# A change to a kernel

A Trainium2 kernel in Tile. Each change is traced through the code before it is run; then its result is given, and at the end why.

## The inputs

From the reference program:

~~~python
D_MODEL = 1024
BATCH = 1
SEQ = 256
DEPTH = 2
MLA_HEADS = 16
MLA_Q_RANK = 384
MLA_KV_RANK = 256
MLA_NOPE = 64
MLA_ROPE = 32
MLA_QK = MLA_NOPE + MLA_ROPE
MLA_V = 64
ROPE_THETA = 10000.0
Q_BLOCK = 128
GLA_HEADS = 4
GLA_DK = D_MODEL // 2 // GLA_HEADS
GLA_DV = D_MODEL // GLA_HEADS
GLA_GATE_RANK = 16
GLA_TAU = 16.0
GLA_CHUNK = 64
PEER_HEADS = 8
PEER_NKEYS = 128
PEER_EXPERTS = PEER_NKEYS * PEER_NKEYS
PEER_QDIM = 128
PEER_HALF = PEER_QDIM // 2
PEER_TOPK = 16
PEER_BLOCK = 128
NORM_EPS = 1e-6
N_MLA = (DEPTH + 1) // 2
N_GLA = DEPTH // 2
DEPTH_2 = 1
CHUNK = 64
D_CONV = 1024
CONV_WIDTH = 3
HEAD_DIM = 64
N_HEADS = 16
D_ATT = N_HEADS * HEAD_DIM
N_GROUPS = 4
EXPERTS_PER_GROUP = 8
N_EXPERTS = N_GROUPS * EXPERTS_PER_GROUP
TOP_K = 2
D_EXPERT = 512
MOE_BLOCK = 256
EPS = 1e-6
SPLITS = (D_CONV, D_CONV, D_CONV, D_ATT, D_ATT, D_ATT, N_HEADS, D_MODEL, D_MODEL)
D_IN_PROJ = sum(SPLITS)
_drawn_inputs = setup_inputs
def setup_inputs(seed=0):
    out = dict(first_inputs(seed))
    for name, value in second_inputs(seed + 1).items():
        if name != "x":
            out[name + "_2"] = value
    return out
def setup_inputs(seed=0):
    import zlib
    import numpy as np
    out = dict(_drawn_inputs(seed))
    spreads = {}
    factors = {'gla_b_g': 3.02, 'conv_b_2': 4.092, 'norm_final_g_2': 2.881}
    for name, (base, spread) in spreads.items():
        noise = np.random.default_rng([zlib.crc32(name.encode()), seed]).standard_normal(out[name].shape)
        drawn = base * np.exp(spread * noise) if base else spread * noise
        out[name] = __import__('jax').numpy.asarray(drawn.astype(out[name].dtype))
    for name, factor in factors.items():
        out[name] = (out[name] * factor).astype(out[name].dtype)
    return out
~~~

## The kernel

This version passes the check below. Parts that the changes do not touch are left out, as marked.

~~~python
import itertools
import math
from contextlib import ExitStack, contextmanager
import numpy as np
import concourse.bass as bass
import concourse.tile as tile
from concourse import mybir
FT = mybir.dt.float32
FR = mybir.dt.float32r
BF = mybir.dt.bfloat16
I32 = mybir.dt.int32
U32 = mybir.dt.uint32
AF = mybir.ActivationFunctionType
OP = mybir.AluOpType
# ... lines 15 to 20 left out
for _n, _k in (("qk_g", 2), ("b_g", 4), ("g_on", 2), ("conv_w", 24), ("conv_b", 8), ("b_forget", 1), ("fin", 8)):
    _col(_n, _k)
NCOLS = sum(v[1] for v in COLS.values())
def _chunks(v):
    return np.ascontiguousarray(v.reshape(-1, 128).T)
def _pack_units(u):
    n = u.shape[0]
    if n % 2:
        u = np.concatenate([u, np.zeros((1,) + u.shape[1:], u.dtype)])
    u = u.reshape(-1, 2, 128, 512).transpose(0, 2, 1, 3)
    return np.ascontiguousarray(u).reshape(-1, 128, 1024)
def pack_tok(w):
    k, n = w.shape
    u = w.reshape(k // 128, 128, n // 512, 512).transpose(2, 0, 1, 3)
    return _pack_units(u.reshape(-1, 128, 512))
def pack_T(w):
    k, n = w.shape
    a = w.reshape(k // 128, 128, n // 128, 128).transpose(2, 1, 0, 3)
    return np.ascontiguousarray(a).reshape(n // 128, 128, k)
def pack_inputs(I):
    o = {}
    o["x"] = np.ascontiguousarray(I["x"].reshape(2, 128, 1024))
    o["pos"] = np.ascontiguousarray(I["positions"].reshape(2, 128).T)
    cols = np.zeros((128, NCOLS), np.float32)
# ... lines 45 to 47 left out
    gq, gk = I["mla_g_qn"][0], I["mla_g_kn"][0]
    put("qk_g", np.stack([np.concatenate([a[:64], np.ones(32, a.dtype)]) for a in (gq, gk)], 1))
    put("b_g", _chunks(I["gla_b_g"][0]))
    put("g_on", _chunks(I["gla_g_on"][0]))
    put("conv_w", np.concatenate([_chunks(I["conv_w_2"][i]) for i in range(3)], 1))
    put("conv_b", _chunks(I["conv_b_2"]))
    put("fin", _chunks(I["norm_final_g_2"]))
    put("b_forget", np.tile(I["b_forget_2"], 6).reshape(96, 1))
    o["cols"] = cols
    o["rows"] = np.ascontiguousarray(np.stack([I["attn_norm_g"][0], I["ffn_norm_g"][0], I["attn_norm_g"][1],
                                               I["ffn_norm_g"][1], I["norm_mix_g_2"], I["norm_ffn_g_2"]]))
    o["qn"] = np.concatenate([gq[64:], gk[64:]])
    o["lat_g"] = np.concatenate([I["mla_g_q_lat"][0], I["mla_g_kv_lat"][0]])
    o["w_down"] = np.ascontiguousarray(I["mla_w_down"][0].reshape(8, 128, 672))
    uq = I["mla_w_uq"][0].reshape(3, 128, 6, 256).transpose(2, 1, 0, 3)
    o["w_uq"] = np.ascontiguousarray(uq).reshape(6, 128, 768)
    kv = I["mla_w_ukv"][0].reshape(256, 16, 2, 64).transpose(0, 2, 1, 3).reshape(256, 2048)
    o["w_ukv"] = pack_tok(kv)
    o["mla_wo"] = pack_tok(I["mla_w_o"][0])
    for l in range(2):
        o[f"pq{l}"] = pack_T(I["peer_w_query"][l])
        sk = np.zeros((128, 256), np.float32)
        sk[0:64, 0:128] = I["peer_sub_keys"][l, 0].T
        sk[64:128, 128:256] = I["peer_sub_keys"][l, 1].T
        o[f"sk{l}"] = sk
        o[f"puv{l}"] = np.concatenate([I["peer_u"][l], I["peer_v"][l]], 1)
    g = I["gla_w_in"][0]
    o["gla_w"] = pack_tok(g[:, :3072])
    o["gla_gl"] = np.ascontiguousarray(g[:, 3072:].reshape(8, 128, 16).transpose(1, 0, 2)).reshape(128, 128)
    o["gla_g2"] = np.ascontiguousarray(I["gla_w_g2"][0])
    o["gla_wo"] = pack_tok(I["gla_w_o"][0])
    w = I["w_in_2"]
    conv = np.stack([pack_T(w[:, s:s + 1024]) for s in (2048, 1024, 0)], 1)
    o["mx_conv"] = np.ascontiguousarray(conv).reshape(24, 128, 1024)
    qk = np.stack([pack_T(w[:, s:s + 1024]) for s in (3072, 4096)], 1)
    o["mx_qk"] = np.ascontiguousarray(qk).reshape(16, 128, 1024)
    o["mx_v"] = pack_tok(w[:, 5120:6144])
    f = w[:, 6144:6160].reshape(8, 128, 16).transpose(1, 0, 2)
    o["mx_f"] = np.ascontiguousarray(np.tile(f, (1, 1, 6))).reshape(128, 768)
    for n, a, b in (("conv", w[:, 6160:7184], I["w_conv_out_2"]), ("att", w[:, 7184:8208], I["w_att_out_2"])):
        g = np.stack([pack_T(a), pack_T(b)], 1)
        o[f"mx_g{n}"] = np.ascontiguousarray(g).reshape(16, 128, 1024)
    o["mx_out"] = pack_tok(I["w_out_2"])
    r = np.concatenate([I["w_router_expert_2"].transpose(1, 0, 2).reshape(1024, 32), I["w_router_group_2"]], 1)
# ... lines 92 to 98 stand in the diff
        self.tc, self.engine, self.last = tc, engine, None
    def __getattr__(self, name):
        f = getattr(self.engine, name)
        def g(*a, **k):
            r = f(*a, **k)
            if self.last is not None:
                self.tc.add_manual_dep(r.ins, self.last, mybir.DependencyInfo(
                    mybir.DependencyClass.NoSync, mybir.DependencyReason.DATA), reason="in order")
            self.last = r.ins.name
            return r
        return g
class K:
    def __init__(self, tc, ins, es):
        self.tc, self.nc, self.i = tc, tc.nc, ins
        nc = self.nc
        self.cp = es.enter_context(tc.tile_pool(name="cp", bufs=1))
        self.pp = es.enter_context(tc.tile_pool(name="pp", bufs=1))
        cp = self.cp
        self.h = self.pp.tile([128, 2, 1024], FT, name="h", tag="h")
        self.cols = cp.tile([128, NCOLS], FT, name="cols")
        self.iota = cp.tile([128, 128], FT, name="iota")
        nc.gpsimd.iota(self.iota, pattern=[[1, 128]], base=0, channel_multiplier=0,
                       allow_small_or_imprecise_dtypes=True)
        self.diag = cp.tile([128, 128], FT, name="diag")
        nc.gpsimd.iota(self.diag, pattern=[[1, 128]], base=0, channel_multiplier=-1,
                       allow_small_or_imprecise_dtypes=True)
        self.mhalf = cp.tile([128, 1], FT, name="mhalf")
        nc.gpsimd.memset(self.mhalf, -0.5)
        self.ident = cp.tile([128, 128], FT, name="ident")
        nc.vector.tensor_scalar(self.ident, self.diag, 0.0, None, op0=OP.is_equal)
        self.flip = 0
        self.ssq = {}
        self.psum = es.enter_context(tc.tile_pool(name="banks", bufs=1, space=PSUM, reuse_waits="tile"))
        self.ahead = []
        self.NQ, self.NG, self.LEAD, self.LATE, self.BG = 2, 10, 13, 36, 1.0
        self.xb = {}
        self.MP, self.G1, self.G2, self.G3, self.G4, self.BK = 34, 0, 4, 2, 1, 3
        self.CP, self.QS, self.KS = 0, 1, 0
# ... lines 137 to 143 stand in the diff
        self.nc.vector.tensor_copy(self.iota4, self.iota[:, :, None].to_broadcast([128, 128, 4]))
    def consts(self):
        self.nc.sync.dma_start(self.cols, self.i["cols"])
    def col(self, name, j=0, p=128):
        s, n = COLS[name]
        return self.cols[:p, s + j:s + j + 1]
    def ps(self, tag="ps"):
        tag = tag if tag in self.banks else ("tp" if tag == "ps" else "ps")
        k = self.banks[tag].pop(0)
        self.banks[tag].append(k)
        return self.bank(k)
    def bank(self, k):
        return self.psum.tile([128, 512], FT, name="ps", tag=f"bank{k}", bufs=1)
    def keep_h(self):
        self.h = self.pp.tile([128, 2, 1024], FT, name="h", tag="h")
        for b in range(2):
            for n in range(2):
                self.nc.gpsimd.tensor_copy(self.h[:, b, n * 512:n * 512 + 1], self.x[1][:, 7, 255:256].bitcast(FT))
                self.copy(self.h[:, b, n * 512:(n + 1) * 512], self.y[b][n])
    def residual(self, banks):
        out = []
        for b, k in banks:
            p = self.bank(k)
            n = len(out) % 2
            self.nc.tensor.matmul(p, self.ident, self.h[:, b, n * 512:(n + 1) * 512], start=True, stop=False,
                                  skip_group_check=True)
            out.append(p)
# ... lines 171 to 173 left out
    def rings(self, name):
        return self.tc.tile_pool(name=name, bufs=1, reuse_waits="tile")
    def experts_pool(self):
        return self.tc.tile_pool(name="we", bufs=1, reuse_waits="tile")
# ... lines 178 to 189 left out
    def phase(self, name, **banks):
        self.banks = {k: list(v) for k, v in banks.items()}
        with self.tc.tile_pool(name=name, bufs=1, reuse_waits="tile") as mp:
# ... lines 193 to 201 left out
    def copy(self, out, src):
        self.flip ^= 1
        if self.flip:
            self.nc.scalar.activation(out, src, AF.Copy)
        else:
            self.nc.vector.tensor_copy(out, src)
    def split(self, src, n=512, pool=False):
# ... lines 209 to 211 left out
        nc.scalar.activation(H[:, :n], src, AF.Copy)
# ... lines 213 to 215 left out
    def split_to(self, H, L, src, scale=None):
        nc = self.nc
        if scale is None:
            nc.scalar.activation(H, src, AF.Copy)
            nc.vector.tensor_tensor(L, src, H.bitcast(FT), op=OP.subtract)
        else:
            nc.scalar.activation(H, src, AF.Copy, scale=scale)
            nc.vector.scalar_tensor_tensor(L, src, scale, H.bitcast(FT), op0=OP.mult, op1=OP.subtract)
# ... lines 224 to 228 left out
    def mm3(self, out, aH, aL, bH, bL, start, stop, **kw):
        mm = self.nc.tensor.matmul
        mm(out, aH, bH, start=start, stop=False, **kw)
        mm(out, aL, bH, start=False, stop=False, **kw)
        mm(out, aH, bL, start=False, stop=stop, **kw)
# ... lines 234 to 237 left out
    def square(self, b, n, src):
        if n == 0:
            self.ssq[b] = self.pp.tile([128, 4], FT, name="st", tag="st", bufs=4)
        j = self.junk = self.pp.tile([128, 512], BF, name="junk", tag="junk")
        self.nc.scalar.activation(j, src, AF.Square, scale=1.0 / 32, accum_out=self.ssq[b][:, n:n + 1])
# ... lines 243 to 246 left out
    def normed(self, b, xn=None, src=None):
        nc = self.nc
        xn = self.raw("xn") if xn is None else xn
# ... lines 250 to 253 left out
        st = self.ssq.pop(b)
        nc.vector.tensor_scalar(st[:, 2:3], st[:, 0:1], st[:, 1:2], 1e-6, op0=OP.add, op1=OP.add)
        nc.gpsimd.tensor_tensor(st[:, 3:4], st[:, 2:3], self.mhalf, op=OP.pow)
        for n in range(2):
            s = slice(n * 512, (n + 1) * 512)
            nc.vector.scalar_tensor_tensor(xn[:, s], src[n], st[:, 3:4], self.grow[:, s], op0=OP.mult, op1=OP.mult)
        return xn
    def warm(self, p, src, n, lhs=None):
        if lhs is None:
            lhs = self.iota4.rearrange("p a b -> p (a b)")[:, 0:128] if src.dtype == BF else self.ident
        out = p[:lhs.shape[-1], :int(np.prod(src.shape[1:]))]
        if len(src.shape) == 3:
            out = out.rearrange("p (a b) -> p a b", a=src.shape[1])
        for _ in range(n):
            self.nc.tensor.matmul(out, lhs, src, start=True, stop=True, skip_group_check=True)
# ... lines 269 to 271 left out
    def norm_b(self, b, xn=None, tags=("ps", "ps"), warm=0):
        xn = self.normed(b, xn)
        self.xb[b] = self.x_tile(b)
        self.tok_T(xn, None, *self.xb[b], None, tags, warm)
    def norm_T(self, tags, src=None, bufs=(None, None), first=False):
        xH = self.lp.tile([128, 8, 256], FR, name="xH", tag="xH")
        xL = self.lp.tile([128, 8, 256], FR, name="xL", tag="xL")
        for b in range(2):
            xn = self.normed(b, bufs[b], src and src[b])
            self.tok_T(xn, b, xH, xL, None, tags[b], self.WN if b and not first else 0)
        self.x = xH, xL
    def proj_tok(self, xH, xL, nk, src, n, evac, it=None, gain=None):
        it = it or self.units(src)
        for j in range(n // 512):
            add = gain is not None
            ps = [self.y[b][j] for b in range(2)] if add else [self.acc(), self.acc()]
            last = add and j == n // 512 - 1
            kept = []
            for c in range(nk):
                if last and c == nk - 4:
                    self.load_gain(*gain)
                kept.append((c, next(it)))
                if last and nk - 4 <= c < nk - 1:
                    continue
                for b in range(2):
                    s = slice(b * 128, (b + 1) * 128)
                    for k, (wH, wL) in kept:
                        self.mm3(ps[b], xH[:, k, s], xL[:, k, s], wH, wL, k == 0 and not add, k == nk - 1,
                                 skip_group_check=add)
# ... lines 301 to 303 left out
    def proj_T(self, xH, xL, src, n, evac, it=None):
        it = it or self.units(src)
        for j in range(n // 128):
            p = self.ps()
            for c in range(8):
                if c % 4 == 0:
                    wH, wL = next(it)
                s = slice((c % 4) * 128, (c % 4 + 1) * 128)
# ... lines 312 to 315 left out
    def causal(self, pool):
        nc = self.nc
        m = pool.tile([128, 384], BF, name="cmask")
# ... lines 319 to 322 left out
    def attention(self, pool, mask, scores, v, scale, oH, oL, qs=None, between=None, lent=None):
        nc = self.nc
        parts = ((0, slice(0, 128)), (1, slice(128, 384)))
        probs = {}
        lent = lent or [pool.tile([128, 4, 384], FT, name=n) for n in ("sm", "pr")]
        def front(hp):
            for hd in (2 * hp, 2 * hp + 1):
# ... lines 330 to 333 left out
                for k, s in parts:
                    nc.vector.tensor_tensor_reduce(sm[:, s], p[:, s], mask[:, s], 1.0, -3.0e38, op0=OP.add,
                                                   op1=OP.max, accum_out=mx[:, k:k + 1])
                if qs is None:
                    nc.vector.tensor_scalar(mx[:, 2:4], mx[:, 0:2], -scale, None, op0=OP.mult)
                    sc = (scale, scale)
# ... lines 340 to 343 left out
                for k, s in parts:
                    nc.scalar.activation(pr[:, s], sm[:, s], AF.Exp, bias=mx[:, 2 + k:3 + k], scale=sc[k],
                                         accum_out=mx[:, 4 + k:5 + k])
# ... lines 347 to 350 left out
        def back(hp):
            po = self.ps("po")
            for e in range(2):
                hd = 2 * hp + e
                pr = probs.pop(hd)
                pt = self.ps("tp")
                for k in range(3):
                    nc.tensor.transpose(pt[:, k * 128:(k + 1) * 128], pr[:, k * 128:(k + 1) * 128], self.ident)
                pT = pool.tile([128, 384], FT, name="pT", bufs=3)
                self.copy(pT, pt[:, :384])
                o = po[e * 64:(e + 1) * 64, :]
                nc.tensor.matmul(o[:, 0:256], v(0, hd), pT[:, 0:256], start=True, stop=False, skip_group_check=True)
                nc.tensor.matmul(o[:, 128:256], v(1, hd), pT[:, 256:384], start=False, stop=True,
                                 skip_group_check=True)
# ... lines 365 to 372 left out
    def mla(self):
        nc, tc = self.nc, self.tc
        with self.phase("mla", acc=(0, 1), tp=(2, 3), sc=(4, 5), po=(6, 7)) as mp:
# ... lines 376 to 381 left out
            self.norm_T((("tp", "tp"), ("po", "po")),
                        [[self.h[:, b, n * 512:(n + 1) * 512] for n in range(2)] for b in range(2)], nb, first=True)
# ... lines 384 to 390 left out
            cuts = (slice(0, 384), slice(384, 672))
            kept = []
            for c in range(8):
# ... lines 394 to 399 left out
                kept.append((c, [self.split(r[:, w], w.stop - w.start) for w in cuts]))
                if c == 6:
                    continue
                for b in range(2):
                    s = slice(b * 128, (b + 1) * 128)
# ... lines 405 to 413 left out
            fr = np.float32(10000.0) ** (-np.arange(16, dtype=np.float32) / np.float32(16))
# ... lines 415 to 425 left out
            c2 = float(np.float32(np.round((2 * math.pi - c1) * 2 ** 22) / 2 ** 22))
            c3 = float(2 * math.pi - c1 - c2)
            for cc in (c1, c2, c3):
                nc.vector.tensor_scalar(tu, tr, cc, None, op0=OP.mult)
# ... lines 430 to 453 left out
            st = mp.tile([128, 2, 5], FT, name="lst")
            junk = mp.tile([128, 384], BF, name="junk")
# ... lines 456 to 461 left out
            for b in range(2):
                a0, a1 = acc[b][0][:, :384], acc[b][1][:, :256]
                nc.scalar.activation(junk[:, :256], a1, AF.Square, scale=1.0 / 16, accum_out=st[:, b, 1:2])
                nc.scalar.activation(junk, a0, AF.Square, scale=384.0 ** -0.5, accum_out=st[:, b, 0:1])
                nc.vector.tensor_scalar(st[:, b, 2:4], st[:, b, 0:2], 1e-6, None, op0=OP.add)
                nc.gpsimd.tensor_tensor(st[:, b, 2:4], st[:, b, 2:4], self.mhalf.to_broadcast([128, 2]), op=OP.pow)
# ... lines 468 to 496 left out
            def kv_proj(t, ev, tag, pool):
                r = self.load(self.i["w_ukv"][t])
                ws = [self.split(r[:, c * 512:(c + 1) * 512], pool=pool) for c in range(2)]
# ... lines 500 to 527 left out
            def q_proj(g, pc, tag, pool):
# ... lines 529 to 531 left out
                ws = [(w[0][:, a:a + 256], w[1][:, a:a + 256]) for w, a in ((wa, 0), (wa, 256), (wb, 0))]
# ... lines 533 to 555 left out
            qk, first = {}, {}
# ... lines 557 to 620 left out
    def experts(self):
        nc, tc = self.nc, self.tc
        mm = nc.tensor.matmul
        y = self.y
        with self.phase("peer", ps=(6, 7), pq=(2, 3)) as mp:
# ... lines 626 to 639 left out
            def query(l, b, h):
# ... lines 641 to 647 left out
                ws = [next(it), next(it)]
# ... lines 649 to 732 left out
            def meet(l, b, idx, gate):
# ... lines 734 to 748 left out
                for k, g in enumerate(got):
# ... lines 750 to 752 left out
                    for n in range(2):
                        mm(y[b][n], d, g[:, 1, n * 512:(n + 1) * 512], start=False, stop=left[l, b] == 0,
                           skip_group_check=True)
# ... lines 756 to 762 left out
            for l in range(2):
                for b in range(2):
                    left[l, b] = 128
                    first = [[0], [1]] if l == b == 0 else [[0, 1]]
# ... lines 767 to 769 left out
            starts = np.concatenate([[0], np.cumsum([16 * len(hs) for _, _, hs in groups])])
            ends = [max(int(t) - self.LEAD, 4 * j) for j, t in enumerate(starts)]
            plan = []
            for j in range(1, len(groups)):
# ... lines 774 to 776 left out
                plan.append((begin, ends[j], parts, groups[j]))
            for _ in prepare(*groups[0]):
                pass
            behind, step, due, slot = None, None, 0, 0
            for j, (l, b, hs) in enumerate(groups):
# ... lines 782 to 784 left out
                for _ in dots(batches):
                    slot += 1
                    if behind is not None:
                        pace += self.BG
                        while behind is not None and (done < pace or slot >= until):
                            done += 1
                            if next(behind, 0) == 0:
                                behind = None
                    while plan and slot >= plan[0][0]:
# ... lines 794 to 797 left out
                        while due < n and slot < end:
                            next(step, None)
# ... lines 800 to 802 left out
                        for _ in step:
                            pass
                        plan.pop(0)
                        step = None
            nb = [mp.tile([128, 2, 1024], FT, name="g", bufs=self.NG).rearrange("p a b -> p (a b)")[:, :1024]
                  for _ in range(3)]
            self.load_gain(4, nb[2])
            self.norm_T((("ps", "ps"), ("pq", "pq")), y, nb)
    def gla(self, mp, b, S):
        nc = self.nc
        mm = nc.tensor.matmul
# ... lines 814 to 816 left out
        some = lambda name: new(name, 4, 128, tag="ga", bufs=6)
# ... lines 818 to 826 left out
        for c in range(8):
            s = slice(c * 16, (c + 1) * 16)
            self.mm3(p[:16, :128], glH[:, s], glL[:, s], xH[:, c, :], xL[:, c, :], c == 0, c == 7)
        glT = new("glT", 128)[:16, :]
        nc.scalar.activation(glT, p[:16, :128], AF.Copy)
# ... lines 832 to 834 left out
        for h in range(4):
            mm(p[:, h * 128:(h + 1) * 128], g2[:, h * 128:(h + 1) * 128], glT, start=True, stop=True)
        for h in range(4):
            nc.vector.tensor_scalar(z[:, h, :], p[:, h * 128:(h + 1) * 128], self.col("b_g", h), None, op0=OP.add)
# ... lines 839 to 852 left out
        nc.scalar.activation(eb, bc, AF.Exp, scale=1.0 / 16)
        nc.scalar.activation(en, bc, AF.Exp, scale=-1.0 / 16)
        nc.scalar.activation(ed, z, AF.Exp, scale=1.0 / 16)
        yield 1
        it = self.units(self.i["gla_w"])
        def proj(out):
            for c in range(8):
                wH, wL = next(it)
                self.mm3(out, xH[:, c, :], xL[:, c, :], wH, wL, c == 0, c == 7)
                yield 1
        def turned(name):
# ... lines 864 to 866 left out
            nc.scalar.activation(t.rearrange("p h t -> p (h t)"), p, AF.Copy)
            p = self.ps()
            for h in range(4):
                nc.tensor.transpose(p[:, h * 128:(h + 1) * 128], t[:, h, :], self.ident)
# ... lines 871 to 882 left out
        for h in range(4):
            nc.tensor.transpose(p[:, h * 128:(h + 1) * 128], kd[:, h, :], self.ident)
        nc.scalar.activation(kdt.rearrange("p h t -> p (h t)"), p, AF.Copy)
# ... lines 886 to 892 left out
        for h in range(4):
            mm(p[:, h * 128:(h + 1) * 128], ki[:, h, :], qd[:, h, :], start=True, stop=True)
# ... lines 895 to 898 left out
        for j in range(4):
            p = self.ps()
            yield from proj(p)
            s = slice((j % 2) * 512, (j % 2 + 1) * 512)
            nc.scalar.activation((v, r)[j // 2][:, s], p, AF.Silu if j > 1 else AF.Copy)
        for h in range(4):
            hv = slice(h * 256, (h + 1) * 256)
            for c in range(2 if b == 0 else 1):
                rw = slice(c * 64, (c + 1) * 64)
                p = self.ps()
                mm(p[:, :256], kdt[rw, h, :], v[rw, hv], start=True, stop=True)
# ... lines 910 to 919 left out
            mm(p[:, :256], att[:, h, :], v[:, hv], start=True, stop=False, skip_group_check=True)
            for c in range(2):
                if b or c:
                    rw = slice(c * 64, (c + 1) * 64)
                    mm(p[rw, :256], qd[:, h, rw], self.S_of(S, h, 2 * b + c - 1), start=False, stop=True,
                       skip_group_check=True)
            st = new("gst", 2, bufs=4)
            junk = new("junk", 256)
            nc.scalar.activation(junk, p[:, :256], AF.Square, accum_out=st[:, 0:1])
            self.rstd1(st[:, 1:2], st[:, 0:1], 256)
            nc.vector.scalar_tensor_tensor(r[:, hv], p[:, :256], st[:, 1:2], r[:, hv], op0=OP.mult, op1=OP.mult)
            yield 1
        oH, oL = self.x_tile(b, "o")
        self.tok_T(r, None, oH, oL, lambda c: self.col("g_on", c % 2))
        yield 1
        it = self.units(self.i["gla_wo"])
        for n in range(2):
            for c in range(8):
                wH, wL = next(it)
                self.mm3(y[n], oH[:, c, :], oL[:, c, :], wH, wL, False, c == 7, skip_group_check=True)
# ... lines 940 to 947 left out
    def tok_T(self, src, b, H, L, scale, tags=("ps", "ps"), warm=0):
        nc = self.nc
        s = slice(None) if b is None else slice(b * 128, (b + 1) * 128)
        for g in range(2):
            p = self.ps(tags[g])
            if g == 0:
                self.warm(p, self.junk, warm)
            for c in range(4):
                nc.tensor.transpose(p[:, c * 128:(c + 1) * 128], src[:, (4 * g + c) * 128:(4 * g + c + 1) * 128],
                                    self.ident)
            if scale is None:
                self.split_to(H[:, 4 * g:4 * g + 4, s], L[:, 4 * g:4 * g + 4, s], p.rearrange("p (c t) -> p c t", c=4))
            else:
                for c in range(4):
                    self.split_to(H[:, 4 * g + c, s], L[:, 4 * g + c, s], p[:, c * 128:(c + 1) * 128],
                                  scale(4 * g + c))
# ... lines 964 to 970 left out
    def mixer(self):
        nc, tc = self.nc, self.tc
        with self.phase("mix", ps=(2, 3, 6), sc=(4, 5), tp=(7,), po=(0, 1)) as mp:
# ... lines 974 to 978 left out
            for c in range(8):
                fH, fL = fs[c // 4]
                s = slice((c % 4) * 96, (c % 4 + 1) * 96)
# ... lines 982 to 986 left out
            nc.vector.tensor_scalar(f, p[:96, :256], self.col("b_forget", 0, 96), None, op0=OP.add)
# ... lines 988 to 993 left out
            id6 = self.ident[:96, 0:96].rearrange("p (g h) -> p g h", g=6)
# ... lines 995 to 999 left out
            part = small("part", BF)
            qa, ka = lent("qa", "zp"), lent("ka", "ac")
            qc, kc = small("qc", BF), small("kc", BF)
# ... lines 1003 to 1013 left out
            self.proj_tok(xH, xL, 8, self.i["mx_v"], 1024,
                          lambda j, b, p: self.copy(v[:, b, j * 512:(j + 1) * 512], p))
# ... lines 1016 to 1019 left out
            def scores(hd, p):
                r = slice((hd % 2) * 64, (hd % 2 + 1) * 64)
                qT, kT = keep["q"], keep["k"]
                qb = mp.tile([96, 256], BF, name="qb", bufs=2)
                nc.vector.tensor_scalar(qb, qc, E[:, hd:hd + 1], None, op0=OP.mult)
                mm = nc.tensor.matmul
                mm(p[:, 0:128], qb[:, 0:128], kc[:, 0:128], start=True, stop=False)
                mm(p[:, 0:128], qT[r, 0:128], kT[r, 0:128], start=False, stop=True)
                mm(p[:, 128:384], qb[:, 128:256], kc, start=True, stop=False)
                mm(p[:, 128:384], qT[r, 128:256], kT[r, :], start=False, stop=True)
            def ev_qk(i, p):
                j, k = divmod(i, 2)
                t = mp.tile([128, 256], FT, name="qk", bufs=5)
                nc.scalar.activation(t, p, AF.Copy, scale=1.0 if k else 0.125)
# ... lines 1034 to 1045 left out
            def ev_conv(i, p):
                j, k = divmod(i, 3)
                if k == 0:
                    cu = mp.tile([128, 256], FT, name="cu", bufs=2)
                    nc.scalar.activation(cu, p, AF.Copy)
                    keep["cu"] = cu
                elif k == 1:
# ... lines 1053 to 1056 left out
                    nc.vector.tensor_scalar(ac, zp[:, 0:256], self.col("conv_w", j), self.col("conv_b", j),
                                            op0=OP.mult, op1=OP.add)
                    for t in (1, 2):
                        nc.vector.scalar_tensor_tensor(ac, zp[:, t:t + 256], self.col("conv_w", 8 * t + j), ac,
# ... lines 1061 to 1070 left out
            def ev_gate(_, p):
# ... lines 1072 to 1074 left out
            for j in range(8):
                self.proj_T(xH, xL, None, 128, ev_gate, it)
                self.proj_T(ycH, ycL, None, 128,
                            lambda _, p: nc.vector.tensor_tensor(mc[:, j, :], p, keep["g"], op=OP.mult), it)
                self.prefetch(mc[:, j, 0:1], 1)
            mH = mp.tile([128, 8, 256], FR, name="mH", tag="ycH")
            mL = mp.tile([128, 8, 256], FR, name="mL", tag="ycL")
            it = self.units(self.i["mx_gatt"])
            def ev_m(j):
                def f(_, p):
                    t = mp.tile([128, 256], FT, name="m", tag="cu", bufs=2)
                    nc.vector.tensor_tensor(t, p, keep["g"], op=OP.mult)
                    nc.vector.tensor_tensor(t, t, mc[:, j, :], op=OP.add)
                    self.split_to(mH[:, j, :], mL[:, j, :], t)
                return f
            for j in range(8):
                self.proj_T(xH, xL, None, 128, ev_gate, it)
# ... lines 1092 to 1102 stand in the diff
                return
            wt = self.wp.tile([128, 1024], FT, name="we", bufs=self.W1)
            self.nc.gpsimd.tensor_copy(wt[:, 0:1], after.bitcast(FT))
            self.nc.sync.dma_start(wt, self.expert_src(len(self.ahead)))
            self.ahead.append(wt)
    def moe(self, out):
        nc, tc = self.nc, self.tc
        y = self.y
        with self.phase("moe", ps=(2, 3, 6, 7)) as mp:
            rw = self.load(self.i["router"], 288)
            lg = mp.tile([128, 2, 40], FT, name="lg")
            nc.gpsimd.memset(lg[:, :, 36:40], -3.0e38)
            tri = mp.tile([128, 128], BF, name="tri")
            nc.gpsimd.tensor_scalar(tri, self.diag, 0.0, None, op0=OP.is_gt)
            ones = mp.tile([128, 128], BF, name="ones")
            nc.gpsimd.memset(ones, 1.0)
            xn = mp.tile([128, 2, 1024], FT, name="xnk")
            xT = mp.tile([128, 8, 256], FT, name="xT")
            xgs = xT.rearrange("p c t -> p (c t)").rearrange("p (k c t) -> p k c t", k=2, c=8)
            mm = nc.tensor.matmul
            for b in range(2):
                self.normed(b, xn[:, b, :])
                for g in range(2):
                    p = self.ps()
                    for c in range(4):
                        nc.tensor.transpose(p[:, c * 128:(c + 1) * 128],
                                            xn[:, b, (4 * g + c) * 128:(4 * g + c + 1) * 128], self.ident)
                    self.copy(xT[:, 4 * g:4 * g + 4, b * 128:(b + 1) * 128], p.rearrange("p (c t) -> p c t", c=4))
                p = self.ps()
                for c in range(8):
                    mm(p[:, :36], xT[:, c, b * 128:(b + 1) * 128], rw[:, c * 36:(c + 1) * 36], start=c == 0, stop=c == 7)
# ... lines 1134 to 1149 left out
            nc.vector.tensor_tensor(oh, self.iota[:, None, 0:4].to_broadcast([128, 2, 4]),
                                    group.to_broadcast([128, 2, 4]), op=OP.is_equal)
# ... lines 1152 to 1158 left out
            M = mp.tile([128, 2, 32], BF, name="M")
            Mk = mp.tile([128, 2, 2, 32], FT, name="Mk")
            for k in range(2):
                for b in range(2):
                    nc.vector.tensor_scalar(Mk[:, k, b], self.iota[:, 0:32], ex[:, b, k:k + 1], None, op0=OP.is_equal)
# ... lines 1164 to 1166 left out
            mm(p[:, 0:64], tri, Mf, start=True, stop=False, skip_group_check=True)
            mm(p[:, 32:64], ones, M[:, 0], start=False, stop=True, skip_group_check=True)
            mm(p[:, 64:96], ones, M[:, 0], start=True, stop=False, skip_group_check=True)
            mm(p[:, 64:96], ones, M[:, 1], start=False, stop=True, skip_group_check=True)
            rank = mp.tile([128, 2, 32], FT, name="rank")
            nc.vector.scalar_tensor_tensor(rank, p[:, 0:64].rearrange("p (b e) -> p b e", b=2), 1.0, M,
                                           op0=OP.add, op1=OP.mult)
            nc.vector.tensor_scalar(rank, rank, -1.0, None, op0=OP.add)
            def slots(q):
                D = mp.tile([128, 2, 4, 32], FT, name="D", bufs=2)
                for b in range(2):
                    for e in range(4):
                        nc.vector.tensor_scalar(D[:, b, e, :], self.iota[:, 0:32],
                                                rank[:, b, 4 * q + e:4 * q + e + 1], None, op0=OP.is_equal)
                return D
            first = [slots(0)]
# ... lines 1183 to 1187 left out
            W = mp.tile([128, 2, 32], FT, name="W")
# ... lines 1189 to 1197 left out
            nc.vector.reciprocal(w1, w1)
            nc.vector.tensor_tensor(w1, w1, mx[:, :, 0:1], op=OP.mult)
            nc.vector.tensor_tensor(wk, wk, w1.to_broadcast([128, 2, 2]), op=OP.mult)
            for b in range(2):
                nc.vector.tensor_scalar(W[:, b], Mk[:, 0, b], wk[:, b, 0:1], None, op0=OP.mult)
                nc.vector.scalar_tensor_tensor(W[:, b], Mk[:, 1, b], wk[:, b, 1:2], W[:, b], op0=OP.mult, op1=OP.add)
            nr = mp.tile([128, 2], FT, name="nr")
            nri = mp.tile([128, 2], I32, name="nri")
            nc.vector.tensor_reduce(nr[:, 0:1], p[:, 64:96], axis=AX.X, op=OP.max)
            nc.vector.tensor_scalar(nr[:, 0:1], nr[:, 0:1], 31.0, None, op0=OP.add)
            nc.vector.tensor_copy(nri[:, 0:1], nr[:, 0:1])
            nc.vector.tensor_scalar(nri[:, 1:2], nri[:, 0:1], 5, None, op0=OP.logical_shift_right)
            NW, NR = self.W1, self.W1 + self.NRAW
            spare = {}
            def expert(n, last, first):
                n %= last
                if n < NW:
                    if first and len(self.ahead):
                        return self.ahead.pop(0)
                    return self.wp.tile([128, 1024], FT, name="we", bufs=NW)
                if n < NR:
                    return self.raw()
                if n < NR + self.W2:
                    return mp.tile([128, 1024], FT, name="we", bufs=self.W2)
                j, k = divmod(n - NR - self.W2, 2)
                if k == 0:
                    pool, tag = ((self.lp, "xH"), (self.lp, "xL"), (self.pp, "h"))[j]
                    spare["t"] = pool.tile([128, 2, 1024], FT, name="wx", tag=tag)
                return spare["t"][:, k, :]
            def weights(first):
                last = NR + self.W2 + (6 if first else 4)
                for n in range(384):
                    ready = first and len(self.ahead) > 0
                    wt = expert(n, last, first)
# ... lines 1232 to 1336 stand in the diff
    nc = bacc.Bacc("TRN2", target_bir_lowering=False, num_devices=1)
    packed = pack_inputs({k: np.asarray(v) for k, v in inputs.items()})
    arrays, ins = {}, {}
    for name, a in packed.items():
        arrays[f"in_{name}_dram"] = a
        ins[name] = nc.dram_tensor(f"in_{name}_dram", a.shape, mybir.dt.from_np(a.dtype), kind="ExternalInput").ap()
    out = nc.dram_tensor("out_0_dram", (2, 128, 1024), FT, kind="ExternalOutput").ap()
    with tile.TileContext(nc, schedule_with_timeline_sim=True) as tc:
        with ExitStack() as es:
            k = K(tc, ins, es)
            k.run(out)
    r = run_bass_kernel_spmd(nc, [arrays], core_ids=[0])
    return np.asarray(r.results[0]["out_0_dram"]).reshape(1, 256, 1024)
~~~

## The check

Each version is built for the chip and then run in the instruction-level simulator with its race detector on. The run must end, and the outputs must be finite and agree with the reference within bounds. A version can fail by a data race, a semaphore race, a deadlock, NaN or inf, wrong values, a read of memory that it has not written, or a refusal by the build. The simulator fills memory that was never written with NaN and refuses most reads of bytes that still belong to an earlier tile. Tile gives a tile its slot at its first write; tiles of one tag take their slots in the order in which the code first writes them, while other ready work may be reordered; a deadlock over slots is found when the kernel is built. The race detector takes semaphore waits and drains, with what follows from them, as order. Queue order serves between TensorE's matmuls and transposes, except in the row-tile case below; on another engine it does not order a compute instruction's write after an earlier compute instruction's read, whatever the distance. It also counts as data races, when nothing orders them, two engines on one PSUM bank and 32-partition quadrant, reads included; two matmuls from different row tiles of one tiling mode into one bank and quadrant; and two Pool instructions in which different Q7 cores both read or both write the same 16 partitions, the cores being counted from each operand's start partition. A wait on an engine's compute instruction covers its earlier compute instructions. Most reads of SBUF or PSUM bytes last written under another tensor's name are refused, padding included.

## Change 1, to the kernel above

~~~diff
--- before.py
+++ after.py
@@ -92,7 +92,8 @@
     o["router"] = np.ascontiguousarray(r.reshape(8, 128, 36).transpose(1, 0, 2)).reshape(128, 288)
     gu = np.stack([I["w_e_gate_2"], I["w_e_up_2"]], 1).reshape(32, 2, 4, 2, 128, 512)
     o["e_gu"] = np.ascontiguousarray(gu.transpose(0, 1, 2, 4, 3, 5)).reshape(32, 8, 128, 1024)
-    o["e_dn"] = np.ascontiguousarray(I["w_e_down_2"].reshape(32, 4, 128, 1024))
+    dn = I["w_e_down_2"].reshape(32, 2, 2, 128, 2, 512)
+    o["e_dn"] = np.ascontiguousarray(dn.transpose(0, 4, 1, 3, 2, 5)).reshape(32, 4, 128, 1024)
     return o
 class InOrder:
     def __init__(self, tc, engine):
@@ -137,7 +138,7 @@
         self.gate = None
         self.junk = None
         self.WN, self.W0, self.WL = 5, 12, 4
-        self.W1, self.W2 = 20, 13
+        self.W1, self.W2 = 20, 12
         self.NRAW, self.NHL, self.NHL1 = 4, 12, 12
     def iotas(self):
         self.iota4 = self.rp.tile([128, 128, 4], BF, name="iota4")
@@ -1092,11 +1093,11 @@
                 self.proj_T(oH, oL, None, 128, ev_m(j), it)
             self.proj_tok(mH, mL, 8, self.i["mx_out"], 1024, self.sums, gain=(5,))
     def expert_src(self, n):
-        q, n = divmod(n, 48)
+        q, n = (0, n) if n < 32 else (8, n - 336) if n >= 368 else divmod(n + 16, 48)
         if n < 32:
             k, n = divmod(n, 16)
             return self.i["e_gu"][4 * q + n % 4, 4 * k + n // 4]
-        return self.i["e_dn"][4 * q + n % 4, (n - 32) // 4]
+        return self.i["e_dn"][4 * q - 4 + n % 4, (n - 32) // 4]
     def prefetch(self, after, n):
         for _ in range(n):
             if len(self.ahead) == self.W1:
@@ -1232,105 +1233,127 @@
                     if not ready:
                         nc.sync.dma_start(wt, self.expert_src(n))
                     yield wt
+            fin = {}
+            stf = mp.tile([128, 2, 4], FT, name="stf")
+            junk = self.pp.tile([128, 512], BF, name="junk", tag="junk")
+            def final_gain():
+                fin["t"] = t = self.pp.tile([128, 2, 1024], FT, name="fin", tag="h")
+                sq1 = t[:, 1, 512:640]
+                c32 = mp.tile([128, 1], FT, name="c32")
+                nc.vector.tensor_scalar(c32, nr[:, 0:1], 0.0, 32.0, op0=OP.mult, op1=OP.add)
+                nc.gpsimd.memset(sq1, 1.0)
+                for g in range(2):
+                    p = self.ps()
+                    for c in range(4):
+                        dg = t[:, 1, 640 + c % 3 * 128:768 + c % 3 * 128]
+                        nc.vector.tensor_scalar(dg, self.ident, self.col("fin", 4 * g + c), c32, op0=OP.mult,
+                                                op1=OP.mult)
+                        mm(p[:, c * 128:(c + 1) * 128], sq1, dg, start=True, stop=True)
+                    nc.vector.tensor_copy(t[:, 0, g * 512:(g + 1) * 512], p)
+            def half_out(n):
+                for b in range(2):
+                    if n == 0 or b == 0:
+                        nc.scalar.activation(junk, y[b][n], AF.Square, accum_out=stf[:, b, n:n + 1])
+                    else:
+                        t = [mp.tile([128, 512], FT, name="ys", bufs=2) for _ in range(2)]
+                        nc.vector.tensor_copy(t[0], y[b][n])
+                        nc.vector.tensor_tensor_reduce(t[1], t[0], y[b][n], 1.0, 0.0, op0=OP.mult, op1=OP.add,
+                                                       accum_out=stf[:, b, n:n + 1])
+                    if n == 0:
+                        nc.vector.tensor_tensor(fin["t"][:, 1, b * 512:(b + 1) * 512], y[b][0],
+                                                fin["t"][:, 0, 0:512], op=OP.mult)
+            def gate_up(q, wts):
+                D = first.pop() if first else slots(q)
+                Dw = mp.tile([128, 2, 4, 32], FT, name="Dw", bufs=2)
+                for b in range(2):
+                    for e in range(4):
+                        x = 4 * q + e
+                        nc.vector.tensor_scalar(Dw[:, b, e, :], self.iota[:, 0:32], rank[:, b, x:x + 1],
+                                                W[:, b, x:x + 1], op0=OP.is_equal, op1=OP.mult)
+                xg = xgs[:, q % 2]
+                for g in range(2):
+                    p = self.ps()
+                    for c in range(4):
+                        for b in range(2):
+                            cc = 4 * g + c
+                            mm(p[:, c * 128:(c + 1) * 128], xn[:, b, cc * 128:(cc + 1) * 128],
+                               D[:, b].rearrange("p e s -> p (e s)"), start=b == 0, stop=b == 1)
+                    nc.scalar.activation(xg[:, 4 * g:4 * g + 4, :], p.rearrange("p (c t) -> p c t", c=4), AF.Copy)
+                pt = self.ps()
+                C = mp.tile([128, 2, 128], FT, name="C", bufs=2)
+                for b in range(2):
+                    nc.tensor.transpose(pt[:, b * 128:(b + 1) * 128], Dw[:, b].rearrange("p e s -> p (e s)"),
+                                        self.ident)
+                nc.vector.tensor_copy(C, pt[:, :256].rearrange("p (b t) -> p b t", b=2))
+                gu = []
+                for k in range(2):
+                    p = self.ps()
+                    gu.append(p)
+                    for c2 in range(4):
+                        ws = [next(wts) for _ in range(4)]
+                        for u in range(2):
+                            for e in range(4):
+                                c = 2 * c2 + u
+                                mm(p[e * 32:(e + 1) * 32, :], xg[:, c, e * 32:(e + 1) * 32],
+                                   ws[e][:, u * 512:(u + 1) * 512], start=c == 0, stop=c == 7,
+                                   skip_group_check=True)
+                hid = mp.tile([128, 512], FT, name="hid")
+                nc.scalar.activation(hid, gu[0], AF.Silu)
+                nc.vector.tensor_tensor(hid, hid, gu[1], op=OP.mult)
+                return hid, C
+            def turn(hid):
+                pt = self.ps()
+                for c in range(4):
+                    nc.tensor.transpose(pt[:, c * 128:(c + 1) * 128], hid[:, c * 128:(c + 1) * 128], self.ident)
+                hT = mp.tile([128, 4, 128], FT, name="hT", bufs=2)
+                nc.vector.tensor_copy(hT, pt.rearrange("p (c s) -> p c s", c=4))
+                return hT
+            def down(n, hT, C, wts):
+                p = self.ps()
+                for c2 in range(2):
+                    ws = [next(wts) for _ in range(4)]
+                    for u in range(2):
+                        for e in range(4):
+                            c = 2 * c2 + u
+                            mm(p[e * 32:(e + 1) * 32, :], hT[:, c, e * 32:(e + 1) * 32],
+                               ws[e][:, u * 512:(u + 1) * 512], start=c == 0, stop=c == 3, skip_group_check=True)
+                ys = mp.tile([128, 512], FT, name="ys", bufs=2)
+                self.copy(ys, p)
+                for b in range(2):
+                    mm(y[b][n], C[:, b, :], ys, start=False, stop=False, skip_group_check=True)
             def experts(once):
                 wts = weights(once)
+                hid, C = gate_up(0, wts)
+                hT = turn(hid)
                 for q in range(8):
-                    D = first.pop() if first else slots(q)
-                    Dw = mp.tile([128, 2, 4, 32], FT, name="Dw", bufs=2)
-                    for b in range(2):
-                        for e in range(4):
-                            x = 4 * q + e
-                            nc.vector.tensor_scalar(Dw[:, b, e, :], self.iota[:, 0:32], rank[:, b, x:x + 1],
-                                                    W[:, b, x:x + 1], op0=OP.is_equal, op1=OP.mult)
-                    xg = xgs[:, q % 2]
-                    for g in range(2):
-                        p = self.ps()
-                        for c in range(4):
-                            for b in range(2):
-                                cc = 4 * g + c
-                                mm(p[:, c * 128:(c + 1) * 128], xn[:, b, cc * 128:(cc + 1) * 128],
-                                   D[:, b].rearrange("p e s -> p (e s)"), start=b == 0, stop=b == 1)
-                        nc.scalar.activation(xg[:, 4 * g:4 * g + 4, :], p.rearrange("p (c t) -> p c t", c=4), AF.Copy)
-                    pt = self.ps()
-                    C = mp.tile([128, 2, 128], FT, name="C", bufs=2)
-                    for b in range(2):
-                        nc.tensor.transpose(pt[:, b * 128:(b + 1) * 128], Dw[:, b].rearrange("p e s -> p (e s)"),
-                                            self.ident)
-                    nc.vector.tensor_copy(C, pt[:, :256].rearrange("p (b t) -> p b t", b=2))
-                    gu = []
-                    for k in range(2):
-                        p = self.ps()
-                        gu.append(p)
-                        for c2 in range(4):
-                            ws = []
-                            for e in range(4):
-                                ws.append(next(wts))
-                            for u in range(2):
-                                for e in range(4):
-                                    c = 2 * c2 + u
-                                    mm(p[e * 32:(e + 1) * 32, :], xg[:, c, e * 32:(e + 1) * 32],
-                                       ws[e][:, u * 512:(u + 1) * 512], start=c == 0, stop=c == 7,
-                                       skip_group_check=True)
-                    hid = mp.tile([128, 512], FT, name="hid")
-                    nc.scalar.activation(hid, gu[0], AF.Silu)
-                    nc.vector.tensor_tensor(hid, hid, gu[1], op=OP.mult)
-                    pt = self.ps()
-                    for c in range(4):
-                        nc.tensor.transpose(pt[:, c * 128:(c + 1) * 128], hid[:, c * 128:(c + 1) * 128], self.ident)
-                    hT = mp.tile([128, 4, 128], FT, name="hT")
-                    nc.vector.tensor_copy(hT, pt.rearrange("p (c s) -> p c s", c=4))
-                    pd = [self.ps(), self.ps()]
-                    for c in range(4):
-                        ws = []
-                        for e in range(4):
-                            ws.append(next(wts))
-                        for n in range(2):
-                            for e in range(4):
-                                mm(pd[n][e * 32:(e + 1) * 32, :], hT[:, c, e * 32:(e + 1) * 32],
-                                   ws[e][:, n * 512:(n + 1) * 512], start=c == 0, stop=c == 3,
-                                   skip_group_check=True)
-                    ys = mp.tile([128, 1024], FT, name="ys")
-                    for n in range(2):
-                        self.copy(ys[:, n * 512:(n + 1) * 512], pd[n])
-                    for b in range(2):
-                        for n in range(2):
-                            mm(y[b][n], C[:, b, :], ys[:, n * 512:(n + 1) * 512], start=False, stop=False,
-                               skip_group_check=True)
+                    if q < 7:
+                        hid, C1 = gate_up(q + 1, wts)
+                    down(0, hT, C, wts)
+                    if q == 7:
+                        half_out(0)
+                    elif q == 6 and once:
+                        final_gain()
+                    hT1 = turn(hid) if q < 7 else None
+                    down(1, hT, C, wts)
+                    hT, C = hT1, C1
+                half_out(1)
             experts(True)
-            fin = self.pp.tile([128, 2, 1024], FT, name="fin", tag="h")
-            sq1 = fin[:, 1, 512:640]
-            c32 = mp.tile([128, 1], FT, name="c32")
-            nc.vector.tensor_scalar(c32, nr[:, 0:1], 0.0, 32.0, op0=OP.mult, op1=OP.add)
-            nc.gpsimd.memset(sq1, 1.0)
-            for g in range(2):
-                p = self.ps()
-                for c in range(4):
-                    dg = fin[:, 1, 640 + c % 3 * 128:768 + c % 3 * 128]
-                    nc.vector.tensor_scalar(dg, self.ident, self.col("fin", 4 * g + c), c32, op0=OP.mult, op1=OP.mult)
-                    mm(p[:, c * 128:(c + 1) * 128], sq1, dg, start=True, stop=True)
-                nc.vector.tensor_copy(fin[:, 0, g * 512:(g + 1) * 512], p)
             rounds = nc.values_load(nri[0:1, 1:2], min_val=1, max_val=8)
             with tc.For_i(1, rounds, 1):
                 nc.vector.tensor_scalar(rank, rank, -32.0, None, op0=OP.add)
                 experts(False)
-            junk = self.pp.tile([128, 512], BF, name="junk", tag="junk")
+            xn = [mp.tile([128, 1024], FT, name="we", bufs=self.W2) for b in range(2)]
             for b in range(2):
-                st = self.pp.tile([128, 4], FT, name="st", tag="st", bufs=4)
-                xn = mp.tile([128, 1024], FT, name="we", bufs=self.W2)
-                nc.scalar.activation(junk, y[b][0], AF.Square, accum_out=st[:, 0:1])
-                if b == 0:
-                    nc.scalar.activation(junk, y[b][1], AF.Square, accum_out=st[:, 1:2])
-                else:
-                    nc.vector.tensor_copy(xn[:, 512:1024], y[b][1])
-                    nc.vector.tensor_tensor_reduce(fin[:, 1, 0:512], xn[:, 512:1024], y[b][1], 1.0, 0.0, op0=OP.mult,
-                                                   op1=OP.add, accum_out=st[:, 1:2])
+                st = stf[:, b, :]
                 nc.vector.tensor_scalar(st[:, 2:3], st[:, 0:1], st[:, 1:2], 1024e-6, op0=OP.add, op1=OP.add)
                 nc.gpsimd.tensor_tensor(st[:, 3:4], st[:, 2:3], self.mhalf, op=OP.pow)
-                for n in range(2):
-                    s = slice(n * 512, (n + 1) * 512)
-                    nc.vector.scalar_tensor_tensor(xn[:, s], y[b][n], st[:, 3:4], fin[:, 0, s], op0=OP.mult,
-                                                   op1=OP.mult)
-                    (nc.sync if n else nc.scalar).dma_start(out[b, :, s], xn[:, s])
+                nc.scalar.activation(xn[b][:, 0:512], fin["t"][:, 1, b * 512:(b + 1) * 512], AF.Copy,
+                                     scale=st[:, 3:4])
+                nc.scalar.dma_start(out[b, :, 0:512], xn[b][:, 0:512])
+            for b in range(2):
+                nc.vector.scalar_tensor_tensor(xn[b][:, 512:1024], y[b][1], stf[:, b, 3:4], fin["t"][:, 0, 512:1024],
+                                               op0=OP.mult, op1=OP.mult)
+                nc.sync.dma_start(out[b, :, 512:1024], xn[b][:, 512:1024])
 def kernel(**inputs):
     import concourse.bacc as bacc
     from concourse.bass_utils import run_bass_kernel_spmd
~~~

### Trace

1. The diff, hunk by hunk.
 - `pack_inputs`: `e_dn` regrouped to [expert, half n, pair c2, partition, u, 512].
 - `__init__`: `W2` goes from 13 to 12, so tag "we" in pool `mp` has 12 slots.
 - `expert_src`: maps stream index n to a DRAM tile in a new order.
 - `moe`: `fin` becomes a dict; new `stf`, and `junk` is made earlier; `final_gain` makes the tile of `self.pp` tag "h" inside the expert pass; `half_out` makes the sums and products; `gate_up`, `turn`, `down` split the old body; `hT` gets 2 slots, `ys` two of 512 columns; the tail reads `stf` and `fin["t"]`.

2. Packing. `w_e_down` rows are split as (c2, u, 128) and columns as (n, 512). After `transpose(0, 4, 1, 3, 2, 5)` the four blocks of an expert are 2n + c2, each row holding u*512 + f. `down` uses `ws[e][:, u * 512:(u + 1) * 512]` with `c = 2 * c2 + u`, which is row block c of half n. The layout agrees.

3. Order of the stream. `gate_up(0)` takes n = 0..31. Trip q=0 takes 32 tiles for `gate_up(1)`, then 8 and 8 for the halves. n=32 gives divmod(48, 48) = (1, 0), which is `e_gu[4...]`; n=64 gives (1, 32), and `4 * q - 4` is 0, block 0. n=72 gives (1, 40), block 2, the second half. n=367 gives (7, 47), experts 24..27, block 3. n=368 gives (8, 32), experts 28..31. The count is 256 + 128 = 384, equal to `range(384)`. The order agrees, including the `prefetch` calls for n < 20.

4. Space. `W2` gives back 4 KiB per partition. `hT` adds 2 KiB, `ys` stays at 4 KiB, `stf` is small. There is no growth.

5. Slots of PSUM. `ps` rotates over four banks. `gate_up` takes two for xg, one for pt, two for gu; the fifth reuses the first xg bank, already copied by the scalar engine. `down` then takes one, and at q=6 `final_gain` takes two whose readers are matmul results copied out at once. No bank is held by something later.

6. `hid` has one slot. `gate_up(q+1)` writes it after `turn` of q ran in the preceding trip, so its readers precede. `C` has two slots: C of q is read by `down(1, ...)` of q, while `gate_up(q+1)` takes the second; `gate_up(q+2)` follows that read. `hT` with two slots is the same: `turn(hid)` for q+1 comes before `down(1)` of q, and the third `turn` after it.

7. Names. `xn` is rebound to a list after the last `experts` call, and `gate_up` looks the cell up only during calls, so it sees the token tile. `C1` at q=7 is the old value and is not used again. Both close.

8. New operands. In `half_out`, `tensor_tensor_reduce` takes `t[0]` from SBUF and `y[b][n]` from PSUM; the Trainium skill's PSUM page allows one PSUM tensor input to VectorE. The `tensor_tensor` product also has one PSUM input. The Pool `pow` is on SBUF only. `half_out(0)` writes `fin["t"][:, 1, 512:1024]` over `sq1` and `dg`, whose matmuls precede; Tile tracks this within one tile.

9. Who else uses tag "h" of `self.pp`? In `expert`, the spare pair is `((self.lp, "xH"), (self.lp, "xL"), (self.pp, "h"))[j]`, one tile [128, 2, 1024] per pair. With `first`, `last = NR + self.W2 + 6`; NW = 20, NR = 24, so last = 24 + 12 + 6 = 42. Residues 36, 37 are xH, 38, 39 are xL, and 40, 41 are "h". With `first` false the `4` keeps residues below 40, so "h" is left alone in the loop.

10. Does the "h" residue come up after `final_gain`? It runs under `elif q == 6 and once`, after `down(0)` of q=6. Tiles taken by then: 8 × 32 = 256, plus 6 × 16 = 96, plus 8, making 360. Still to come are n = 360..383. 360 % 42 = 24, as 42 × 8 = 336. So n=375 has residue 39, n=376 has 40 and n=377 has 41; 378 has 0. At n=376, `divmod(40 - 24 - 12, 2)` = (2, 0), so `spare["t"] = pool.tile(..., tag="wx"...)` is made with `tag=tag` "h" on `self.pp`.
 With the old 13 slots the modulus was 43: 360 - 344 = 16 and 383 - 344 = 39, so "h" (41, 42) would not have come up. The new value moves it into the window.

11. Correction to step 10: the quoted name is `name="wx", tag=tag`; the tag is "h". The finding stands.

12. How many slots has "h"? `self.pp` is made with `bufs=1`, and neither `fin` nor `wx` passes its own `bufs`. So `fin` (first written at q=6 by the memset or `dg`) holds the only slot, and `wx` of n=376 must wait until `fin` is released.

13. When is `fin` released? Its accessors include the tail: `nc.scalar.activation(xn[b][:, 0:512], fin["t"][:, 1, ...], ...)` and the read of `fin["t"][:, 0, 512:1024]`. The tail needs `stf[:, b, 1:2]`, which `half_out(1)` writes from `y[b][1]` after `down(1)` of q=7. That `down(1)` takes n = 376..383, whose first four tiles are `ws` of c2=0, e=0 and e=1 being the two halves of `wx`.
 The circle: `wx` needs `fin` released; `fin` needs its last reads; those need `y[b][1]` complete; that needs `wx` loaded. Could `wx` take the slot before `fin`? Tiles of one tag are first written in code order, and `fin` is written at n=360. In the rounds loop `half_out(0)` reads `fin` too, later still.

14. Could the order of earlier "h" tiles matter? n=334, 335 (residues 40, 41 of the eighth cycle) are consumed in `gate_up(7)`, before `final_gain`, so `fin` itself gets its slot. Only the following tile is stuck.

15. Weighing. Packing, stream order, banks and operands close. The tag "h" cycle holds on every schedule, since it follows from slot count and code order, and it is met at build time by the scheduler. The forecast is a deadlock over the slot shared by `fin` and the `wx` tile of n=376.

Verdict before the run: it deadlocks (chance of passing: 4 in 100).

### Result

The version deadlocked.

~~~text
DeadlockException: Deadlock detected!
Tile wx_17058 (needed by I-17059, InstDMACopy from kernel.py::1234) is waiting for a slot of tag 'h' of pool 'pp' (bufs=1); all of that tag's slots are held by fin_16950.
If the tiles on a line above must be live at the same time, raise bufs= for their tag or give some of them another tag.
  line 1367, in kernel: with tile.TileContext(nc, schedule_with_timeline_sim=True) as tc:
~~~

## Trying a fix

Steps 10 to 13 found this: wx_17058, loaded by I-17059, is the tile of n=376, and fin_16950 holds the one slot of "h". The repair must send n=376 and n=377 past residues 40 and 41, leaving `W2`, its space and earlier rotations unchanged.

~~~diff
--- before.py
+++ after.py
@@ -1212,5 +1212,5 @@
             spare = {}
             def expert(n, last, first):
-                n %= last
+                n = (n + 2 if first and n >= 376 else n) % last
                 if n < NW:
                     if first and len(self.ahead):
~~~

In the first pass n=376..383 become 378..385, residues 0..7 modulo 42: slots of `self.wp`, whose previous tiles n=336..343 are read in `gate_up(7)`. `self.ahead` is empty by then, and "h" is last a weight tile at n=334 and 335, before `final_gain`. The loop keeps modulus 40. No slot is added, so space is unchanged. The remaining risk is a later fault that the deadlock hid, in the new tail or in `half_out`. Chance of passing: 84 in 100.

The patched version passed the check.

The run confirms the reading: with n=376 and 377 moved off "h" the check passes, though the patched version was not run on a chip. The patch cures the fault: n=376 and 377 now wait for `self.wp` slots whose last reads, in `gate_up(7)`, do not depend on them. It gives up one last borrowing of the "h" tile for weights; n=376 and 377 use `self.wp` instead, as n=378..383 did before the patch. No later fault showed in the tail or `half_out`.

## Why change 1 failed

A tile keeps its slot until its last access, and a later tile of the same tag waits for that where the tag has no spare slot: this is Tile's rule. The code gives the tag one slot, and the index 376 comes from counting the stream. The circle closes because the waiting weight tile feeds `down(1)` at q=7, on which the tail's last reads of `fin` depend. Before the change `fin` was made after `experts(True)`, behind the first pass's weight tiles of tag "h".

On a chip. The build stops while the instructions are being ordered, so no program exists and nothing reaches a chip.

The trace in hindsight. The forecast was right. Step 10 decided it with n=376, and steps 12 and 13 closed the circle. Step 3 has "n=367 gives (7, 47), experts 24..27": that index gives expert 27 alone, since 47 % 4 = 3; the four experts are those of n = 364..367. Likewise its "n=368 gives (8, 32), experts 28..31" names expert 28 alone; the four are n = 368..371. Step 10 quotes `tag="wx"`, where the code has `name="wx", tag=tag`; step 11 corrects it. The patched version, which differs in one line of `expert`, bears out the checks of packing, stream order and banks in the simulator.

To carry over. When a long-lived tile is moved earlier into a stream that cycles through borrowed tags, list which later stream indices fall on its tag with the new modulus, and check that, where the tag has no spare slot, the tile's last accesses do not depend on any of them.
